# A change to a kernel

A Trainium2 kernel in Tile. Each change is traced through the code before it is run; then its result is given, and at the end why.

## The inputs

From the reference program:

~~~python
D_MODEL = 1024
BATCH = 1
SEQ = 512
DEPTH = 2
GRID_W = 64
CTX_LEN = 256
N_EVEN = (DEPTH + 1) // 2
N_ODD = DEPTH // 2
N_SUB = 3
D_FF = 2816
HEAD_DIM = 64
NA_HEADS = 12
NA_WIN_ROWS = 8
NA_WIN_COLS = 16
NA_QCOL_BLOCK = 16
NA_KCOL_BLOCK = 32
NA_W = NA_HEADS * HEAD_DIM
FNET_GROUPS = 4
FNET_GROUP_DIM = 64
FNET_W = FNET_GROUPS * FNET_GROUP_DIM
IN_EVEN = 3 * NA_W + FNET_W
MIX_EVEN = NA_W + FNET_W
GQA_Q_HEADS = 8
GQA_KV_HEADS = 2
GQA_Q_W = GQA_Q_HEADS * HEAD_DIM
GQA_KV_W = GQA_KV_HEADS * HEAD_DIM
SGU_GROUPS = 4
SGU_CHUNK = 128
SGU_GROUP_DIM = 128
SGU_W = SGU_GROUPS * SGU_GROUP_DIM
IN_ODD = GQA_Q_W + 2 * GQA_KV_W + 2 * SGU_W
MIX_ODD = GQA_Q_W + SGU_W
Q_BLOCK = 128
ROPE_THETA = 10000.0
EPS = 1e-6
NEG_INF = -1e30
kernel_name = "hybrid_natten_fnet_gqa_sgu_macaron_dit"
_drawn_inputs = setup_inputs
def setup_inputs(seed: int = 0) -> dict:
    key = jax.random.key(seed)
    ks = jax.random.split(key, 20)
    D = D_MODEL
    def nrm(k, shape, scale):
        return jax.random.normal(k, shape, jnp.float32) * scale
    return {
        "x": nrm(ks[0], (BATCH, SEQ, D), 1.0),
        "c": nrm(ks[1], (BATCH, D), 1.0),
        "ctx": nrm(ks[2], (BATCH, CTX_LEN, D), 1.0),
        "c_ctx": nrm(ks[3], (D,), 1.0),
        "norm_g": 1.0 + nrm(ks[4], (DEPTH, N_SUB, D), 0.02),
        "w_mod": nrm(ks[5], (DEPTH, D, N_SUB * 3 * D), 0.5 * D ** -0.5),
        "b_mod": nrm(ks[6], (DEPTH, N_SUB * 3 * D), 0.02),
        "ffn_w_gu": nrm(ks[7], (DEPTH, 2, D, 2 * D_FF), D ** -0.5),
        "ffn_w_down": nrm(ks[8], (DEPTH, 2, D_FF, D), D_FF ** -0.5),
        "w_in_ab": nrm(ks[9], (N_EVEN, D, IN_EVEN), D ** -0.5),
        "w_out_ab": nrm(ks[10], (N_EVEN, MIX_EVEN, D), MIX_EVEN ** -0.5),
        "qk_g_a": 1.0 + nrm(ks[11], (N_EVEN, 2, HEAD_DIM), 0.02),
        "rpb_a": nrm(ks[12], (N_EVEN, NA_HEADS, 2 * NA_WIN_ROWS - 1, 2 * NA_WIN_COLS - 1), 0.05),
        "w_in_cd": nrm(ks[13], (N_ODD, D, IN_ODD), D ** -0.5),
        "w_out_cd": nrm(ks[14], (N_ODD, MIX_ODD, D), MIX_ODD ** -0.5),
        "qk_g_d": 1.0 + nrm(ks[15], (N_ODD, 2, HEAD_DIM), 0.02),
        "v_g_c": 1.0 + nrm(ks[16], (N_ODD, SGU_W), 0.02),
        "w_s_c": nrm(ks[17], (N_ODD, SGU_GROUPS, SGU_CHUNK, SGU_CHUNK), SGU_CHUNK ** -0.5),
        "b_s_c": 1.0 + nrm(ks[18], (N_ODD, SGU_GROUPS, SGU_CHUNK), 0.02),
    }
def setup_inputs(seed=0):
    import zlib
    import numpy as np
    out = dict(_drawn_inputs(seed))
    spreads = {}
    factors = {'ctx': 2.768,
     'norm_g': 6.658,
     'qk_g_a': 8.0,
     'rpb_a': 26.195,
     'qk_g_d': 23.169,
     'v_g_c': 37.985,
     'b_s_c': 40.829}
    for name, (base, spread) in spreads.items():
        noise = np.random.default_rng([zlib.crc32(name.encode()), seed]).standard_normal(out[name].shape)
        drawn = base * np.exp(spread * noise) if base else spread * noise
        out[name] = __import__('jax').numpy.asarray(drawn.astype(out[name].dtype))
    for name, factor in factors.items():
        out[name] = (out[name] * factor).astype(out[name].dtype)
    return out
~~~

## The kernel

This version passes the check below. Parts that the changes do not touch are left out, as marked.

~~~python
import math
from contextlib import ExitStack
import concourse.bass as bass
import concourse.tile as tile
from concourse import mybir
from concourse._compat import with_exitstack
from concourse.masks import make_identity
F32 = mybir.dt.float32
F32R = mybir.dt.float32r
BF16 = mybir.dt.bfloat16
AF = mybir.ActivationFunctionType
ALU = mybir.AluOpType
AX = mybir.AxisListType
PSUM = bass.MemoryType.PSUM
DRAM = bass.MemoryType.DRAM
P = 128
D = 1024
KT = D // P
S = 512
# ... lines 20 to 30 stand in the diff
KEY0 = (0, 64, 192, 256)
LAT = (0, S)
CT = (S, CTX)
LA, LB = (0, 256), (256, 256)
@with_exitstack
def hybrid_backbone_kernel(ctx: ExitStack, tc: tile.TileContext, A: dict, out: bass.AP, stop=None):
    nc = tc.nc
    V, ACT, PE, POOL = nc.vector, nc.scalar, nc.tensor, nc.gpsimd
    const = ctx.enter_context(tc.tile_pool(name="const", bufs=1))
    big = ctx.enter_context(tc.tile_pool(name="big", bufs=1))
    sm = ctx.enter_context(tc.tile_pool(name="sm", bufs=2))
    wraw = ctx.enter_context(tc.tile_pool(name="wraw", bufs=2))
    pp = ctx.enter_context(tc.tile_pool(name="pp", bufs=4, space=PSUM))
    dram = ctx.enter_context(tc.tile_pool(name="dram", bufs=1, space=DRAM))
    def bank():
        return pp.tile([P, 512], F32, tag="ps", name="ps", bufs=4)
    def bank2():
        return pp.tile([P, 1024], F32, tag="pb", name="pb", bufs=2)
# ... lines 49 to 51 left out
    POOL.memset(ones, 1.0)
# ... lines 53 to 57 left out
    hh = big.tile([P, KT, T], F32R, tag="hh", name="hh")
    hl = big.tile([P, KT, T], F32R, tag="hl", name="hl")
    st = {"x": big.tile([P, KT, T], F32, tag="x", name="x")}
# ... lines 61 to 65 left out
    def load_constants():
        for l, name in enumerate(("ab", "cd")):
            g = const.tile([P, 2], F32, name="gq" + name)
            nc.gpsimd.dma_start(g, A["gqk_" + name])
            V.tensor_scalar(g[:, 0:1], g[:, 0:1], HD ** -0.5, None, ALU.mult)
            cst["g", l] = g
        cst["sel", 0] = const_r("sel_ab", [P, 2, 4])
        cst["bsel", 0] = const_r("bsel_ab", [36, 2, P])
        cst["sel", 1] = const_r("sel_cd", [P, 5, 10])
        cst["bsel", 1] = const_r("bsel_cd", [42, 5, P])
        cst["rot"] = const_r("rot", [P, P])
    def vec_index(col0):
        return 1 if col0 >= S else 0
    pending = []
    def pump(n=1):
        for _ in range(n):
            if pending:
                try:
                    next(pending[0])
                except StopIteration:
                    pending.pop(0)
    def drain():
        while pending:
            pump()
    def load_silc(mp):
        silc = mp.tile([P, 2, D], F32, tag="silc", name="silc", bufs=1)
# ... lines 92 to 106 stand in the diff
        for v in vecs:
            md = mod[:, l, v, m0 + k0:m0 + k1]
            V.tensor_tensor(md, md, bmod[:, l, m0 + k0:m0 + k1], op=ALU.add)
            if kind == 1:
                V.scalar_tensor_tensor(gsc[:, v, l * 3 + s, k0:k1], md, 1.0, ng[:, l * 3 + s, k0:k1], ALU.add, ALU.mult)
            if kind == 2:
                V.tensor_scalar(hgt[:, v, l * 3 + s, k0:k1], md, 0.5 if s != 1 else 1.0, None, ALU.mult)
# ... lines 114 to 123 stand in the diff
    def sqrt_table():
        d = sm.tile([P, 1], F32, tag="warm", name="warm")
        ACT.activation(d, ones[:, 0:1], AF.Sqrt)
    def rsqrt_newton(y, v, pool, shape, tag):
        t = pool.tile(shape, F32, tag=tag, name=tag)
        ACT.activation(y, v, AF.Sqrt)
        V.reciprocal(y, y)
        V.tensor_tensor(t, y, y, op=ALU.mult)
        V.tensor_tensor(t, t, v, op=ALU.mult)
        V.tensor_scalar(t, t, -0.5, 1.5, ALU.mult, ALU.add)
        V.tensor_tensor(y, y, t, op=ALU.mult)
    class Norm:
        def __init__(self, c0, n, l, s):
            self.c0, self.n, self.l, self.s = c0, n, l, s
            self.acc = sm.tile([P, 512], F32, tag="nacc", name="nacc", bufs=2)
        def add(self, kt):
            xs = st["x"][:, kt, self.c0:self.c0 + self.n]
            if kt == 0:
                ACT.activation(self.acc[:, :self.n], xs, AF.Square)
            else:
                sq = sm.tile([P, 512], F32, tag="t2", name="t2")
                ACT.activation(sq[:, :self.n], xs, AF.Square)
                V.tensor_tensor(self.acc[:, :self.n], self.acc[:, :self.n], sq[:, :self.n], op=ALU.add)
        def sums(self):
            nt = self.n // P
            ps = bank()
            for i in range(nt):
                PE.matmul(ps[:, i:i + 1], self.acc[:, i * P:(i + 1) * P], ones[:, 0:1], start=True, stop=True)
            ms = sm.tile([P, 4], F32, tag="ms", name="ms")
            V.tensor_scalar(ms[:, :nt], ps[:, :nt], 1.0 / D, EPS, ALU.mult, ALU.add)
            y = sm.tile([P, 4], F32, tag="ry", name="ry")
            rsqrt_newton(y[:, :nt], ms[:, :nt], sm, [P, nt], "rt")
            self.dg = sm.tile([P, 512], F32, tag="t2", name="t2")
            V.tensor_tensor(self.dg[:, :self.n].rearrange("p (a b) -> p a b", a=nt), ident[:, None, :].broadcast_to([P, nt, P]),
                            y[:, :nt, None].broadcast_to([P, nt, P]), op=ALU.mult)
        def spread(self):
            self.rb = bank()
            PE.matmul(self.rb[:, :self.n], ones, self.dg[:, :self.n], start=True, stop=True)
        def tile(self, kt):
            c0, n, l, s = self.c0, self.n, self.l, self.s
            v = vec_index(c0)
            t = sm.tile([P, 512], F32, tag="t2", name="t2")
            V.scalar_tensor_tensor(t[:, :n], st["x"][:, kt, c0:c0 + n], gsc[:, v, l * 3 + s, kt:kt + 1], self.rb[:, :n], ALU.mult, ALU.mult)
            sh = mod[:, l, v, s * 24 + kt:s * 24 + kt + 1]
            hi = hh[:, kt, c0:c0 + n]
            ACT.activation(hi, t[:, :n], AF.Identity, bias=sh)
            V.scalar_tensor_tensor(hl[:, kt, c0:c0 + n], t[:, :n], sh, hi, ALU.add, ALU.subtract)
        def steps(self, w0=1, w1=2):
            for _ in range(w0):
                yield
            self.sums()
            for _ in range(w1):
                yield
            self.spread()
            for kt in range(KT):
                self.tile(kt)
    def wsplit(pool, r, bufs, tag="w"):
        n = r.shape[-1]
        h = pool.tile([P, n], F32R, tag=tag + "h", name="wh", bufs=bufs)
        lo = pool.tile([P, n], F32R, tag=tag + "l", name="wl", bufs=bufs)
        ACT.copy(h, r)
        V.tensor_tensor(lo, r, h, op=ALU.subtract)
        return h, lo
    def wload(src, n=2048, parts=2):
        r = wraw.tile([P, 2048], F32, tag="wr", name="wr")
        nc.sync.dma_start(r[:, :n], src)
        return [r[:, i * n // parts:(i + 1) * n // parts] for i in range(parts)]
    def by_k(w, k=KT):
        h, lo = (a.rearrange("p (k c) -> p k c", k=k) for a in w)
        return [(h[:, i], lo[:, i]) for i in range(k)]
    def mm3(o, wh, wl, rh, rl, start, stop):
        PE.matmul(o, wh, rh, start=start, stop=False)
        PE.matmul(o, wh, rl, start=False, stop=False)
        PE.matmul(o, wl, rh, start=False, stop=stop)
    def mmh(o, w, kt, cs, c0, n, start, stop):
        mm3(o, w[kt][0][:, cs], w[kt][1][:, cs], hh[:, kt, c0:c0 + n], hl[:, kt, c0:c0 + n], start, stop)
# ... lines 200 to 334 stand in the diff
                ACT.copy(ah[:, :n_all], sg[:, :n_all])
                V.tensor_tensor(al[:, :n_all], sg[:, :n_all], ah[:, :n_all], op=ALU.subtract)
                return ah, al
            def activate(b, cb):
                sg = fp.tile([P, T], F32, tag="sg", name="sg", bufs=1)
                for c0, n, g, u in [(0, S, b[0], b[1])] + ([(S, CTX, cb[:, :CTX], cb[:, CTX:])] if with_ctx else []):
                    ACT.activation(sg[:, c0:c0 + n], g, AF.Silu)
                    V.tensor_tensor(sg[:, c0:c0 + n], sg[:, c0:c0 + n], u, op=ALU.mult)
                return finish(sg)
            def mmg(o, w, kt, c0, n, start, stop):
                mm3(o, w[0], w[1], hh[:, kt, c0:c0 + n], hl[:, kt, c0:c0 + n], start, stop)
            def gu_ctx(w):
                cb = bank()
                for j in range(2):
                    for kt in range(KT):
# ... lines 350 to 408 stand in the diff
                POOL.tensor_tensor(f3, a11, a21, op=ALU.subtract)
                POOL.tensor_tensor(a21, a21, a22, op=ALU.add)
                s1 = put(a21)
                POOL.tensor_tensor(a11, a21, a11, op=ALU.subtract)
                s2 = put(a11)
                POOL.tensor_tensor(a12, a12, a11, op=ALU.subtract)
                s4 = put(a12)
# ... lines 416 to 432 stand in the diff
                bb = bank2()
# ... lines 434 to 446 stand in the diff
                p7 = bank()[:, :nh]
                product(p7, s3, *tb[2])
                V.tensor_tensor(u2, p7, u2, op=ALU.add)
                V.tensor_tensor(x5, x5, u2, op=ALU.add)
                V.tensor_tensor(sg[:, H2], sg[:, H2], x5, op=ALU.mult)
                p4 = bank()[:, :nh]
                product(p4, w22, *tb[3])
# ... lines 454 to 469 stand in the diff
                def down(dt, w, c0, n):
                    po = bank()
                    for i in range(nf):
                        cs = slice(i * P, i * P + P)
                        mm3(po[:, :n], w[0][:, cs], w[1][:, cs], acts[i][0][:, c0:c0 + n], acts[i][1][:, c0:c0 + n], i == 0, i == nf - 1)
                    residual(po[:, :n], dt, c0, n, l, s)
                    pump()
                    if norms:
                        nm = norms[vec_index(c0)]
                        nm.add(dt)
                        if dt == KT - 1:
                            pending.append(nm.steps(2, 4) if c0 == 0 else nm.steps(1, 3))
                    elif last:
                        nc.sync.dma_start(out[:, dt], st["x"][:, dt, :S])
                ws = []
                order = [(b, q) for b in range(KT) for q in (LAT, CT)]
                if last:
                    order = [(b, q) for q in (LAT, CT) for b in range(KT)]
                for b, q in order:
# ... lines 489 to 497 stand in the diff
        nl = Norm(*LAT, 0, 0)
# ... lines 499 to 531 stand in the diff
            if kt == 3:
                nctx.sums()
            if kt == 4:
                nctx.spread()
            for k in ((), (), (), (), (0, 1), (2, 3), (4, 5), (6, 7))[kt]:
# ... lines 537 to 543 stand in the diff
            if c0 + w > width:
                continue
            o = rows[:sel.shape[-1], c0:c0 + w]
            sq = sm.tile([P, 512], F32, tag="nacc", name="nacc", bufs=2)
            ACT.activation(sq[:, :w], q[:, c0:c0 + w], AF.Square)
            sh = sm.tile([P, 512], F32R, tag="t2", name="sqh")
            sl = ap.tile([P, 512], F32R, tag="sql", name="sql", bufs=1)
            V.tensor_copy(sh[:, :w], sq[:, :w])
            V.tensor_tensor(sl[:, :w], sq[:, :w], sh[:, :w], op=ALU.subtract)
            PE.matmul(o, sel, sh[:, :w], start=f, stop=False)
            PE.matmul(o, sel, sl[:, :w], start=False, stop=e)
    def rows_inverse(ap, nrow, nrow_c, e, rows, rr):
        parts = []
        used = 0
        for c0, w, n in ((0, S, nrow), (S, CTX, nrow_c)):
            parts.append((c0, w, n, used, used + n * w // e))
            used += n * w // e
        rs = ap.tile([nrow, T], F32, tag="rows", name="rows", bufs=1)
        v = ap.tile([used, e], F32, tag="cv", name="cv", bufs=1)
        if nrow_c < nrow:
            POOL.memset(rs[:, S:], 0.0)
        for c0, w, n, p0, p1 in parts:
            V.tensor_scalar(rs[:n, c0:c0 + w], rows[:n, c0:c0 + w], 1.0 / HD, EPS, ALU.mult, ALU.add)
            nc.sync.dma_start(v[p0:p1], rs[:n, c0:c0 + w].rearrange("r (i e) -> r i e", e=e))
        y = ap.tile([used, e], F32, tag="cy", name="cy", bufs=1)
        rsqrt_newton(y, v, ap, [used, e], "ct")
        for c0, w, n, p0, p1 in parts:
# ... lines 571 to 577 left out
    def transpose(o, p, n):
        for c in range(n):
            PE.transpose(out=o[:, c * P:(c + 1) * P], in_=p[:, c * P:(c + 1) * P], identity=ident)
# ... lines 581 to 587 left out
    def weave(main, filler, share):
        done = 0.0
# ... lines 590 to 598 left out
        for _ in filler:
            pass
    def out_proj(att, wname, l, with_ctx, next_sub):
# ... lines 602 to 607 left out
        norms = [Norm(*q, *next_sub) for q in streams]
        lag = 3
        order = []
# ... lines 611 to 616 left out
        with tc.tile_pool(name="outp%d" % l, bufs=1, reuse_waits="tile") as op:
            ws = []
            for d, q in order:
# ... lines 620 to 622 left out
                po = bank()
# ... lines 624 to 630 left out
    def mixer_even():
        xd = dram.tile([P, KT, T], F32, name="xd")
        with tc.tile_pool(name="mix0", bufs=1, reuse_waits="tile") as mp:
            att = [None] * KT
            def k3(dt):
                return mp.tile([P, T], dt, tag="k3", name="k3", bufs=15)
            with tc.tile_pool(name="in0", bufs=1, reuse_waits="tile") as ip:
# ... lines 638 to 645 left out
                b2 = bank2()
# ... lines 647 to 651 left out
                drain()
# ... lines 653 to 671 left out
                def qk_norm(t):
                    rs = qk_raw[t]
                    rows = bank2()
# ... lines 675 to 708 left out
                for b in range(3):
                    b2 = bank2()
                    banks = [b2[:, :512], b2[:, 512:], bank()]
                    for hf, r in enumerate(wload(A["wv_ab"][b])):
                        w = split(r, 4)
                        for i in range(NTT):
                            o = banks[i // 2][:, (i % 2) * 256:(i % 2) * 256 + 256]
                            ts = slice(i * P, i * P + P)
                            for k in range(4):
                                kt = hf * 4 + k
                                first = hf == 0 and k == 0 and i % 2 == 0
# ... lines 720 to 726 left out
                drain()
# ... lines 728 to 731 left out
                def fourier():
                    cs_h, cs_l = wsplit(ip, wload(A["dft_c"], 256, 1)[0], 1, tag="dft")
                    fw = wload(A["wf_ab"])
                    for g in range(2):
# ... lines 736 to 747 left out
                        for i0 in (0, 3):
                            po = bank2()
# ... lines 750 to 776 left out
                fill = filler()
                def attention():
# ... lines 779 to 785 left out
                    def stage_s(u):
# ... lines 787 to 790 left out
                            keep[t] = (sm.tile([P, 512], F32, tag="nacc", name="al", bufs=2).rearrange("p (a b) -> p a b", a=4), ip.tile([P, 2, P], F32, tag="ac", name="ac", bufs=1))
# ... lines 792 to 796 left out
                            keep[t, a] = [ip.tile([P, 6], F32, tag="sums", name="sums", bufs=2), None, None]
                        sums = keep[t, a][0]
                        ps = bank()
                        s = sm.tile([P, 512], F32, tag="t2", name="t2")
# ... lines 801 to 880 left out
    def mixer_odd():
        with tc.tile_pool(name="mix1", bufs=1, reuse_waits="tile") as mp:
            att = [None] * KT
            def k2(dt):
                return mp.tile([P, S], dt, tag="k2", name="k2", bufs=16)
            with tc.tile_pool(name="in1", bufs=1, reuse_waits="tile") as ip:
# ... lines 887 to 892 left out
                b2 = bank2()
# ... lines 894 to 898 left out
                drain()
                raws = []
                rows = None
                for n in range(6):
# ... lines 903 to 920 left out
                    if n == 1:
                        val = ip.tile([P, NTT, P], F32, name="val")
                        rows = bank2()
# ... lines 924 to 939 left out
                bs = ip.tile([P, 4, P], F32, name="bs")
# ... lines 941 to 944 left out
                def qk_norm():
# ... lines 946 to 949 left out
                    for i, q in enumerate([ktile] + qt):
# ... lines 951 to 956 left out
                        th = ip.tile([P, S], F32R, tag="sqh", name="sqh", bufs=1)
                        tl = ip.tile([P, S], F32R, tag="sql", name="sql", bufs=1)
# ... lines 959 to 964 left out
                        t2 = sm.tile([P, S], F32, tag="nacc", name="nacc", bufs=2)
# ... lines 966 to 976 left out
                def sgu(g, tails):
                    ru, rs = wload(A["wus_cd"][g])
# ... lines 979 to 984 left out
                    u = sm.tile([P, S], F32, tag="t2", name="u")
                    ACT.activation(u, pu, AF.Gelu_apprx_tanh)
                    ws = split(rs)
# ... lines 988 to 992 left out
                    sv = sm.tile([P, S], F32, tag="t2", name="sv")
# ... lines 994 to 996 left out
                def sgu_tail(g, sv, u):
# ... lines 998 to 1001 left out
                    vt = sm.tile([P, 512], F32, tag="nacc", name="vt", bufs=2).rearrange("p (a b) -> p a b", a=4)
# ... lines 1003 to 1008 left out
                    vn = sm.tile([P, 512], F32, tag="nacc", name="vn", bufs=2).rearrange("p (a b) -> p a b", a=4)
# ... lines 1010 to 1013 left out
                    po = bank()
                    for n in range(4):
                        PE.matmul(po[:, n * P:(n + 1) * P], vn[:, n], wsT[:, g], start=True, stop=True)
                    m = sm.tile([P, 512], F32, tag="nacc", name="m", bufs=2).rearrange("p (a b) -> p a b", a=4)
# ... lines 1018 to 1032 left out
                def attention():
# ... lines 1034 to 1044 left out
                            keep[t, a] = [ip.tile([P, 4], F32, tag="sums", name="sums", bufs=2), None]
# ... lines 1046 to 1065 left out
                    def stage_p(u):
# ... lines 1067 to 1071 left out
                        sums, po = keep[t, a]
# ... lines 1073 to 1085 left out
                    for i in range(nu + 2):
# ... lines 1087 to 1089 left out
                        if i >= 2:
                            stage_p(units[i - 2])
                            if late:
                                stage_o(late.pop())
                            if units[i - 2][1:] == (1, 3):
                                late.append(units[i - 2][0])
# ... lines 1096 to 1099 left out
                    stage_o(late.pop())
                pending.append(qk_norm())
                tails = []
                for _ in sgu_all((0, 1), tails):
                    pump()
                drain()
                def filler():
                    yield from sgu_all((2, 3), tails)
                    while tails:
                        step(tails)
                        yield 0.5
                weave(attention(), filler(), 0.25)
            out_proj(att, "wout_cd", 1, False, (1, 2))
    LC = (0, 1)
    def dump(w):
# ... lines 1115 to 1138 stand in the diff
        return np.ascontiguousarray(a)
    def lat(a):
        return a.reshape(8, 8, 8, -1).transpose(1, 0, 2, 3).reshape(512, -1)
    def blocks(w, n):
        k, m = w.shape
        return c(w.reshape(k // 128, 128, m // n, n).transpose(2, 1, 0, 3).reshape(m // n, 128, -1))
    def pairs(b):
        m, p, n = b.shape
        return c(b.reshape(m // 2, 2, p, n).transpose(0, 2, 1, 3).reshape(m // 2, p, 2 * n))
    o = {}
    xt = np.concatenate([lat(i["x"][0]), i["ctx"][0]], axis=0).T
    o["xT"] = c(xt.reshape(8, 128, 768).transpose(1, 0, 2))
    o["cb"] = c(np.broadcast_to(np.stack([i["c"][0], i["c_ctx"]])[None], (128, 2, 1024)))
# ... lines 1152 to 1170 stand in the diff
    o["wqk_ab"] = c(qk.transpose(3, 2, 0, 1, 4).reshape(6, 128, 2048))
    wv = wi[:, 1536:2304].reshape(2, 4, 128, 3, 256)
    o["wv_ab"] = c(wv.transpose(3, 2, 0, 1, 4).reshape(3, 128, 2048))
    o["wf_ab"] = pairs(blocks(wi[:, 2304:], 128))[0]
    o["wout_ab"] = pairs(blocks(i["w_out_ab"][0], 128))
    o["gqk_ab"] = c(np.concatenate([i["qk_g_a"][0], i["qk_g_a"][0]], axis=1).T)
    sel = np.zeros((128, 2, 4), np.float32)
    for a in range(2):
        for h in range(2):
            sel[h * 64:h * 64 + 64, a, 2 * a + h] = 1
    o["sel_ab"] = sel
# ... lines 1182 to 1186 left out
    for n, j in enumerate((0, 1, 3)):
        qcol = (16 * j + np.arange(2)[:, None, None] * 8 + c8[None, None, :] + 0 * r8[None, :, None]).reshape(-1)
        qrow = (0 * np.arange(2)[:, None, None] + 0 * c8[None, None, :] + r8[None, :, None]).reshape(-1)
        k0 = (0, 8, 24, 32)[j]
        kcol = (k0 + np.arange(4)[:, None, None] * 8 + c8[None, None, :] + 0 * r8[None, :, None]).reshape(-1)
        krow = (0 * np.arange(4)[:, None, None] + 0 * c8[None, None, :] + r8[None, :, None]).reshape(-1)
# ... lines 1193 to 1202 left out
    cs = np.zeros((128, 256))
# ... lines 1204 to 1216 left out
    order = [h for t in range(4) for h in (t, t + 4)]
# ... lines 1218 to 1249 left out
def kernel(stop=None, **inputs):
# ... lines 1251 to 1265 left out
~~~

## The check

Each version is built for the chip and then run in the instruction-level simulator with its race detector on. The run must end, and the outputs must be finite and agree with the reference within bounds. A version can fail by a data race, a semaphore race, a deadlock, NaN or inf, wrong values, a read of memory that it has not written, or a refusal by the build. The simulator fills memory that was never written with NaN and refuses most reads of bytes that still belong to an earlier tile. Tile gives a tile its slot at its first write; tiles of one tag take their slots in the order in which the code first writes them, while other ready work may be reordered; a deadlock over slots is found when the kernel is built.

## Change 1, to the kernel above

~~~diff
--- before.py
+++ after.py
@@ -20,11 +20,9 @@
 CTX = 256
 T = S + CTX
 NTT = T // P
-CHUNKS = (4, 4, 4, 4, 2, 4)
-CHUNKS_S = (3, 3, 3, 3, 3, 3, 2, 2)
-NSLOT = 8
+CHUNKS = (3, 3, 3, 3, 3, 3, 2, 2)
 NACT = 3
-NDIRECT = 4
+NDIRECT = (6, 3, 3, 3)
 HD = 64
 EPS = 1e-6
 NA = 768
@@ -92,15 +90,13 @@
         nc.sync.dma_start(silc, A["cb"])
         ACT.activation(silc, silc, AF.Silu)
         return silc
-    def mod_tile(mp, silc, l, m, vecs):
-        w = mp.tile([P, D], F32, tag="wm", name="wm", bufs=3)
-        nc.sync.dma_start(w, A["wmod"][l, m])
+    def mod_row(w, silc, l, m, vecs):
         for v in vecs:
             if v == 1:
                 POOL.tensor_tensor(w, w, silc[:, v], op=ALU.mult)
                 ACT.activation(w, w, AF.Copy, accum_out=mod[:, l, v, m:m + 1])
                 continue
-            junk = mp.tile([P, D], BF16, tag="junk", name="junk", bufs=1)
+            junk = sm.tile([P, D], BF16, tag="t2", name="junk")
             V.tensor_tensor_reduce(junk, w, silc[:, v], 1.0, 0.0, ALU.mult, ALU.add, mod[:, l, v, m:m + 1])
     def mod_finish(l, s, kind, vecs, k0=0, k1=8):
         m0 = s * 24 + kind * 8
@@ -114,10 +110,14 @@
     def mod_jobs(items):
         jobs = []
         for (l, s, kind, vecs) in items:
-            for kt in range(8):
-                def job(mp, silc, l=l, s=s, kind=kind, vecs=vecs, kt=kt):
-                    mod_tile(mp, silc, l, s * 24 + kind * 8 + kt, vecs)
-                    if kt == 7:
+            for kt in range(0, 8, 2):
+                def job(silc, l=l, s=s, kind=kind, vecs=vecs, kt=kt):
+                    m = s * 24 + kind * 8 + kt
+                    w = wraw.tile([P, 2, D], F32, tag="wr", name="wm")
+                    nc.sync.dma_start(w, A["wmod"][l, m:m + 2].rearrange("m p d -> p m d"))
+                    for i in range(2):
+                        mod_row(w[:, i], silc, l, m + i, vecs)
+                    if kt == 6:
                         mod_finish(l, s, kind, vecs)
                 jobs.append(job)
         return jobs
@@ -200,135 +200,41 @@
     def residual(ps_ap, dt, c0, n, l, s):
         xs = st["x"][:, dt, c0:c0 + n]
         V.scalar_tensor_tensor(xs, ps_ap, hgt[:, vec_index(c0), l * 3 + s, dt:dt + 1], xs, ALU.mult, ALU.add)
-    GATE, UP = slice(0, P), slice(P, 2 * P)
     def ffn(l, f, with_ctx, jobs=(), next_sub=None, opening=False):
         s = 0 if f == 0 else 2
         fi = l * 2 + f
         jobs = list(jobs)
         n_all = T if with_ctx else S
-        with tc.tile_pool(name=f"ffn{fi}", bufs=2, reuse_waits="tile") as fp:
-            def load_gu(ft):
-                return sum((by_k(wsplit(fp, r, 6), 4) for r in wload(A["wgu"][fi, ft])), [])
-            def activate(b, cb):
-                sg = fp.tile([P, T], F32, tag="sg", name="sg", bufs=1)
-                for c0, n, g, u in [(0, S, b[0], b[1])] + ([(S, CTX, cb[:, :CTX], cb[:, CTX:])] if with_ctx else []):
-                    ACT.activation(sg[:, c0:c0 + n], g, AF.Silu)
-                    V.tensor_tensor(sg[:, c0:c0 + n], sg[:, c0:c0 + n], u, op=ALU.mult)
-                ah = fp.tile([P, T], F32R, tag="ah", name="ah", bufs=4)
-                al = fp.tile([P, T], F32R, tag="al", name="al", bufs=4)
-                ACT.copy(ah[:, :n_all], sg[:, :n_all])
-                V.tensor_tensor(al[:, :n_all], sg[:, :n_all], ah[:, :n_all], op=ALU.subtract)
-                return ah, al
-            def gu_ctx(w):
-                cb = bank()
-                for o, cs in ((cb[:, :CTX], GATE), (cb[:, CTX:], UP)):
-                    for kt in range(KT):
-                        mmh(o, w, kt, cs, S, CTX, kt == 0 and cs is GATE, kt == KT - 1 and cs is UP)
-                return cb
-            def gu(ft):
-                w = load_gu(ft)
-                b2 = bank2()
-                b = (b2[:, :512], b2[:, 512:])
-                for o, cs in zip(b, (GATE, UP)):
-                    for kt in range(KT):
-                        mmh(o, w, kt, cs, 0, S, kt == 0, kt == KT - 1)
-                return activate(b, gu_ctx(w) if with_ctx else None)
-            def lead(ws, each=None):
-                b2 = [bank2(), bank2()]
-                bs = [(b[:, :512], b[:, 512:]) for b in b2] + [(bank(), bank())]
-                parts = [LAT] if with_ctx else [LA, LB]
-                for i, (c0, n) in enumerate(parts):
-                    for kt in range(KT):
-                        if each is not None:
-                            each(kt)
-                        for w, b in zip(ws, bs):
-                            for o, cs in zip(b, (GATE, UP)):
-                                mmh(o[:, c0:c0 + n], w, kt, cs, c0, n, kt == 0 and i == 0, kt == KT - 1 and i == len(parts) - 1)
-                        pump()
-                drain()
-                return [activate(b, gu_ctx(w) if with_ctx else None) for w, b in zip(ws, bs)]
-            acts0 = []
-            silc = None
-            if opening:
-                acts0 = start_up(fp, lead)
-            else:
-                acts0 = lead([load_gu(ft) for ft in range(3)])
-            if opening:
-                load_constants()
-            if jobs:
-                silc = load_silc(fp)
-            per = max(8, -(-len(jobs) // 15))
-            def some_jobs():
-                for _ in range(per):
-                    if jobs:
-                        jobs.pop(0)(fp, silc)
-            ft = len(acts0)
-            queue = list(acts0)
-            for ci, nf in enumerate(CHUNKS):
-                while len(queue) < nf:
-                    queue.append(gu(ft))
-                    ft += 1
-                    some_jobs()
-                acts, queue = queue[:nf], queue[nf:]
-                last = ci == len(CHUNKS) - 1
-                norms = {}
-                if last and next_sub is not None:
-                    sqrt_table()
-                    norms = {0: Norm(*LAT, *next_sub), 1: Norm(*CT, *next_sub)}
-                def down(blk, w, c0, n):
-                    wh, wl = w
-                    for j in range(2):
-                        po = bank()
-                        for i in range(nf):
-                            cs = slice(i * 256 + j * P, i * 256 + j * P + P)
-                            mm3(po[:, :n], wh[:, cs], wl[:, cs], acts[i][0][:, c0:c0 + n], acts[i][1][:, c0:c0 + n], i == 0, i == nf - 1)
-                        dt = blk * 2 + j
-                        residual(po[:, :n], dt, c0, n, l, s)
-                        pump()
-                        if norms:
-                            nm = norms[vec_index(c0)]
-                            nm.add(dt)
-                            if dt == KT - 1:
-                                pending.append(nm.steps(2, 4) if c0 == 0 else nm.steps(1, 3))
-                        elif last:
-                            nc.sync.dma_start(out[:, dt], st["x"][:, dt, :S])
-                ws = []
-                order = [(b, q) for b in range(4) for q in (LAT, CT)]
-                if last:
-                    order = [(b, q) for q in (LAT, CT) for b in range(4)]
-                for b, q in order:
-                    if q is CT and not with_ctx:
-                        continue
-                    if q is LAT and b % 2 == 0:
-                        ws += [wsplit(fp, r, 6) for r in wload(A["wdn%d" % ci][fi, b // 2], 512 * nf)]
-                    down(b, ws[b], *q)
-            while jobs:
-                jobs.pop(0)(fp, silc)
-    def ffn_s(l, f, with_ctx, next_sub=None):
-        s = 0 if f == 0 else 2
-        fi = l * 2 + f
-        n_all = T if with_ctx else S
         nh = n_all // 2
         H1, H2 = slice(0, nh), slice(nh, n_all)
         TOP, BOT = slice(0, 4), slice(4, 8)
-        with tc.tile_pool(name=f"ffn{fi}", bufs=2, reuse_waits="tile") as fp:
+        nslot = 6 if jobs else 8
+        with tc.tile_pool(name=f"ffn{fi}", bufs=1, reuse_waits="tile") as fp:
             def slot():
-                return (fp.tile([P, 512], F32R, tag="wh", name="wh", bufs=NSLOT), fp.tile([P, 512], F32R, tag="wl", name="wl", bufs=NSLOT))
-            def put(src):
-                h, lo = slot()
+                return (fp.tile([P, 512], F32R, tag="wh", name="wh", bufs=nslot), fp.tile([P, 512], F32R, tag="wl", name="wl", bufs=nslot))
+            def tt(dt=F32R):
+                return fp.tile([P, 4 * nh], dt, tag="tt", name="tt", bufs=8)
+            def lead_slots():
+                ws = [slot() for _ in range(nslot)]
+                per = 4 * nh // 512
+                parts = []
+                for _ in range(-(-2 * (12 - nslot) // per)):
+                    t = tt()
+                    parts += [t[:, i * 512:(i + 1) * 512] for i in range(per)]
+                ws += [(parts[2 * i], parts[2 * i + 1]) for i in range(12 - nslot)]
+                return [ws[4 * i:4 * i + 4] for i in range(3)]
+            def fill(w, src, eng=V):
+                h, lo = w
                 n = src.shape[-1]
                 ACT.copy(h[:, :n], src)
-                V.tensor_tensor(lo[:, :n], src, h[:, :n], op=ALU.subtract)
-                return h, lo
+                eng.tensor_tensor(lo[:, :n], src, h[:, :n], op=ALU.subtract)
+                return w
+            def put(src):
+                return fill(slot(), src)
             def k4(w):
                 return [tuple(a.rearrange("p (k c) -> p k c", k=4)[:, i] for a in w) for i in range(4)]
-            def load_gu(*fts):
-                rs = [wload(A["wgs"][fi - 1, ft], 2048, 4) for ft in fts]
-                ws = [[] for _ in fts]
-                for i in (0, 2):
-                    for r, w in zip(rs, ws):
-                        w += list(zip(k4(put(r[i])), k4(put(r[i + 1]))))
-                return ws
+            def lead_k(w):
+                return [tuple(tuple(a[:, (kt % 2) * 256 + j * P:(kt % 2) * 256 + j * P + P] for a in w[kt // 2]) for j in range(2)) for kt in range(KT)]
             def finish(sg):
                 ah = fp.tile([P, T], F32R, tag="ah", name="ah", bufs=NACT)
                 al = fp.tile([P, T], F32R, tag="al", name="al", bufs=NACT)
@@ -350,59 +256,61 @@
                         mmg(cb[:, j * CTX:(j + 1) * CTX], w[kt][j], kt, S, CTX, kt == 0 and j == 0, kt == KT - 1 and j == 1)
                 return cb
             def gu(ft):
-                w, = load_gu(ft)
+                g0, u0, g1, u1 = (k4(put(a)) for a in wload(A["wgs"][fi, ft - 3], 2048, 4))
+                w = list(zip(g0 + g1, u0 + u1))
                 b2 = bank2()
                 b = (b2[:, :512], b2[:, 512:])
                 for j in range(2):
                     for kt in range(KT):
                         mmg(b[j], w[kt][j], kt, 0, S, kt == 0, kt == KT - 1)
                     pump()
-                r = activate(b, gu_ctx(w) if with_ctx else None)
-                pump()
-                return r
-            def lead(ws):
-                bs = [(b[:, :512], b[:, 512:]) for b in (bank2(), bank2())]
+                return activate(b, gu_ctx(w) if with_ctx else None)
+            def lead(ws, each=None):
+                bs = [(b[:, :512], b[:, 512:]) for b in (bank2(), bank2())] + [(bank(), bank())]
                 parts = [LAT] if with_ctx else [LA, LB]
                 for i, (c0, n) in enumerate(parts):
                     for kt in range(KT):
+                        if each is not None:
+                            each(kt)
                         for w, b in zip(ws, bs):
                             for j in range(2):
                                 mmg(b[j][:, c0:c0 + n], w[kt][j], kt, c0, n, kt == 0 and i == 0, kt == KT - 1 and i == len(parts) - 1)
                         pump()
                 drain()
-                return [activate(b, gu_ctx(w) if with_ctx else None) for w, b in zip(ws, bs)]
+                return [activate(b, gu_ctx(w) if with_ctx else None) for w, b in list(zip(ws, bs))[::-1]][::-1]
             tb = []
             def combos():
-                th = [fp.tile([P, 4, nh], F32R, name="th%d" % i, bufs=1) for i in range(4)]
-                tl = [fp.tile([P, 4, nh], F32R, name="tl%d" % i, bufs=1) for i in range(4)]
-                tb.extend(zip(th, tl))
                 def tmp(tag):
                     return sm.tile([P, 512], F32, tag=tag, name="tsum", bufs=2)[:, :nh]
                 def done(i, k, t):
-                    ACT.copy(th[i][:, k], t)
-                    V.tensor_tensor(tl[i][:, k], t, th[i][:, k], op=ALU.subtract)
+                    ACT.copy(tb[i][0][:, k], t)
+                    V.tensor_tensor(tb[i][1][:, k], t, tb[i][0][:, k], op=ALU.subtract)
+                def sums(e, o, first, *terms):
+                    op = ALU.subtract
+                    e.tensor_tensor(o, first[0], terms[0][0], op=op)
+                    e.tensor_tensor(o, o, terms[0][1], op=op)
+                    e.tensor_tensor(o, o, first[1], op=ALU.add)
+                for _ in range(4):
+                    tb.append(tuple(tt().rearrange("p (k c) -> p k c", k=4) for _ in range(2)))
+                bl = [[[(hh[:, kt, q], hl[:, kt, q]) for q in (H1, H2)] for kt in (k, k + 4)] for k in range(4)]
                 for k in range(4):
-                    b11, b12, b21, b22 = ((hh[:, kt, q], hl[:, kt, q]) for kt in (k, k + 4) for q in (H1, H2))
+                    (b11, b12), (b21, b22) = bl[k]
                     a = tmp("nacc")
-                    V.tensor_tensor(a, b12[0], b11[0], op=ALU.subtract)
-                    V.tensor_tensor(a, a, b11[1], op=ALU.subtract)
-                    V.tensor_tensor(a, a, b12[1], op=ALU.add)
+                    sums(V, a, b12, b11)
+                    done(0, k, a)
                     b = tmp("t2")
                     V.tensor_tensor(b, b22[0], a, op=ALU.subtract)
-                    done(0, k, a)
                     V.tensor_tensor(b, b, b22[1], op=ALU.add)
-                    a = tmp("nacc")
-                    V.tensor_tensor(a, b, b21[0], op=ALU.subtract)
                     done(1, k, b)
-                    V.tensor_tensor(a, a, b21[1], op=ALU.subtract)
-                    done(3, k, a)
                     b = tmp("t2")
-                    POOL.tensor_tensor(b, b22[0], b12[0], op=ALU.subtract)
-                    POOL.tensor_tensor(b, b, b12[1], op=ALU.subtract)
-                    POOL.tensor_tensor(b, b, b22[1], op=ALU.add)
+                    sums(POOL, b, b22, b12)
                     done(2, k, b)
+                for k in range(4):
+                    b = tmp("nacc")
+                    sums(POOL, b, [x[:, k] for x in tb[1]], bl[k][1][0])
+                    done(3, k, b)
             def gu_w(ft):
-                a11, a21, a12, a22 = wload(A["wgs"][fi - 1, ft], 2048, 4)
+                a11, a21, a12, a22 = wload(A["wgs"][fi, ft - 3], 2048, 4)
                 w11 = put(a11)
                 w12 = put(a12)
                 f3 = fp.tile([P, 512], F32, tag="s3", name="s3", bufs=1)
@@ -416,17 +324,16 @@
                 s3 = put(f3)
                 w22 = put(a22)
                 def product(o, w, bh, bl):
-                    wk = k4(w)
-                    for k in range(4):
-                        mm3(o, wk[k][0], wk[k][1], bh[:, k], bl[:, k], k == 0, k == 3)
-                def tmp():
-                    return sm.tile([P, 512], F32, tag="nacc", name="u", bufs=2)[:, :nh]
+                    for k, wk in enumerate(k4(w)):
+                        mm3(o, wk[0], wk[1], bh[:, k], bl[:, k], k == 0, k == 3)
+                def tmp(tag):
+                    return sm.tile([P, 512], F32, tag=tag, name="u", bufs=2)[:, :nh]
                 ba = bank2()
                 p1, p2 = ba[:, :nh], ba[:, 512:512 + nh]
                 product(p1, w11, hh[:, TOP, H1], hl[:, TOP, H1])
                 product(p2, w12, hh[:, BOT, H1], hl[:, BOT, H1])
                 sg = fp.tile([P, T], F32, tag="sg", name="sg", bufs=1)
-                x1 = sm.tile([P, 512], F32, tag="t2", name="x1")[:, :nh]
+                x1 = tmp("t2")
                 ACT.copy(x1, p1)
                 V.tensor_tensor(sg[:, H1], p2, x1, op=ALU.add)
                 ACT.activation(sg[:, H1], sg[:, H1], AF.Silu)
@@ -434,13 +341,13 @@
                 p5, p6 = bb[:, :nh], bb[:, 512:512 + nh]
                 product(p5, s1, *tb[0])
                 product(p6, s2, *tb[1])
-                u2 = tmp()
+                u2 = tmp("nacc")
                 V.tensor_tensor(u2, p6, x1, op=ALU.add)
-                x5 = sm.tile([P, 512], F32, tag="t2", name="x5")[:, :nh]
+                x5 = tmp("t2")
                 ACT.copy(x5, p5)
                 p3 = bank()[:, :nh]
                 product(p3, s4, hh[:, BOT, H2], hl[:, BOT, H2])
-                u4 = tmp()
+                u4 = tmp("nacc")
                 V.tensor_tensor(u4, u2, x5, op=ALU.add)
                 V.tensor_tensor(sg[:, H2], p3, u4, op=ALU.add)
                 ACT.activation(sg[:, H2], sg[:, H2], AF.Silu)
@@ -454,16 +361,41 @@
                 V.tensor_tensor(u2, u2, p4, op=ALU.subtract)
                 V.tensor_tensor(sg[:, H1], sg[:, H1], u2, op=ALU.mult)
                 return finish(sg)
-            queue = lead(load_gu(0, 1))
-            combos()
-            ft = 2
-            for ci, nf in enumerate(CHUNKS_S):
+            silc = load_silc(fp) if jobs else None
+            rows = [tt(F32)[:, :D] for _ in range(4)] if opening else None
+            ws = lead_slots()
+            if opening:
+                queue = start_up(rows, silc, ws, lead_k, fill, lead)
+                load_constants()
+            else:
+                for i in range(3):
+                    r = wload(A["wgl"][fi, i], 2048, 4)
+                    for w, a in zip(ws[i], r):
+                        fill(w, a)
+                queue = lead([lead_k(w) for w in ws])
+            ndirect = NDIRECT[fi]
+            if ndirect == 3:
+                combos()
+            ft = 3
+            def some_jobs(n):
+                for _ in range(n):
+                    if jobs:
+                        jobs.pop(0)(silc)
+            if opening:
+                some_jobs(4)
+            per = -(-len(jobs) // 16)
+            for ci, nf in enumerate(CHUNKS):
                 while len(queue) < nf:
-                    queue.append((gu if ft < NDIRECT else gu_w)(ft))
+                    queue.append((gu if ft < ndirect else gu_w)(ft))
                     ft += 1
+                    if ft == ndirect:
+                        combos()
+                    some_jobs(per)
                 acts, queue = queue[:nf], queue[nf:]
-                last = ci == len(CHUNKS_S) - 1
+                last = ci == len(CHUNKS) - 1
                 norms = {}
+                if last:
+                    some_jobs(len(jobs))
                 if last and next_sub is not None:
                     sqrt_table()
                     norms = {0: Norm(*LAT, *next_sub), 1: Norm(*CT, *next_sub)}
@@ -489,9 +421,11 @@
                     if q is CT and not with_ctx:
                         continue
                     if q is LAT and b % 4 == 0:
-                        ws += [put(r) for r in wload(A["wds%d" % ci][fi - 1, b // 4], 512 * nf, 4)]
+                        for r in wload(A["wdn%d" % ci][fi, b // 4], 512 * nf, 4 if nf > 2 else 2):
+                            w = put(r)
+                            ws += [w] if nf > 2 else [[a[:, i * 256:(i + 1) * 256] for a in w] for i in range(2)]
                     down(b, ws[b], *q)
-    def start_up(fp, lead):
+    def start_up(rows, silc, slots, lead_k, fill, lead):
         x = st["x"]
         nc.sync.dma_start(ng, A["ng"])
         nc.sync.dma_start(bmod, A["bmod"])
@@ -499,33 +433,25 @@
         for kt in range(KT):
             nc.sync.dma_start(x[:, kt, :S], A["xT"][:, kt, :S])
             nl.add(kt)
-        silc = load_silc(fp)
         sqrt_table()
         for kt in range(KT):
             nc.sync.dma_start(x[:, kt, S:], A["xT"][:, kt, S:])
         nl.sums()
         nl.spread()
-        nw = 3
-        ws = []
-        for _ in range(nw):
-            w = []
-            for _ in range(2):
-                w += by_k([fp.tile([P, 1024], F32R, tag="w" + q, name="w0", bufs=6) for q in "hl"], 4)
-            ws.append(w)
         nctx = Norm(*CT, 0, 0)
         def each(kt):
             for kind in (1, 0):
-                mod_tile(fp, silc, 0, kind * 8 + kt, (0, 1))
+                m = kind * 8 + kt
+                w = rows[(2 * kt + kind) % 4]
+                nc.sync.dma_start(w, A["wmod"][0, m])
+                mod_row(w, silc, 0, m, (0, 1))
                 mod_finish(0, 0, kind, (0,), kt, kt + 1)
             r = wraw.tile([P, 2048], F32, tag="wr", name="wr")
-            for i in range(nw):
-                nc.sync.dma_start(r[:, i * 256:(i + 1) * 256], A["wgu"][0, i, :, kt * 256:(kt + 1) * 256])
+            for i in range(3):
+                nc.sync.dma_start(r[:, i * 256:(i + 1) * 256], A["wgl"][0, i, :, kt * 256:(kt + 1) * 256])
             nl.tile(kt)
-            for i in range(nw):
-                ri = r[:, i * 256:(i + 1) * 256]
-                h, lo = ws[i][kt]
-                ACT.copy(h, ri)
-                (POOL if i == 0 else V).tensor_tensor(lo, ri, h, op=ALU.subtract)
+            for i in range(3):
+                fill([a[:, (kt % 2) * 256:(kt % 2) * 256 + 256] for a in slots[i][kt // 2]], r[:, i * 256:(i + 1) * 256], POOL if i == 0 else V)
             if kt == 2:
                 for k in range(KT):
                     nctx.add(k)
@@ -537,7 +463,7 @@
                 for kind in (1, 0):
                     mod_finish(0, 0, kind, (1,), k, k + 1)
                 nctx.tile(k)
-        return lead(ws, each)
+        return lead([lead_k(w) for w in slots], each)
     FULL = slice(0, P)
     def head_rms(ap, q, sel, width, rows, first, last):
         for (c0, w), f, e in zip((LAT, CT), first, last):
@@ -1115,24 +1041,23 @@
         drain()
         for kt in range(KT):
             nc.sync.dma_start(out[:, kt, :w], st["x"][:, kt, :w])
-    ffn(0, 0, True, mod_jobs([(0, 0, 2, LC)] + [(0, s, k, LC) for s in (1, 2) for k in (1, 0, 2)]
-                             + [(1, 0, k, LC) for k in (1, 0, 2)] + [(1, 1, k, LC) for k in (1, 0)] + [(1, 1, 2, (0,))]
-                             + [(1, 2, k, (0,)) for k in (1, 0, 2)]), (0, 1), opening=True)
+    ffn(0, 0, True, mod_jobs([(0, 0, 2, LC)] + [(0, s, k, LC) for s in (1, 2) for k in (1, 0, 2)]), (0, 1), opening=True)
     if stop == "ffn0":
         return dump(T)
     mixer_even()
     if stop == "mix0":
         return dump(T)
-    ffn_s(0, 1, True, (1, 0))
+    ffn(0, 1, True, mod_jobs([(1, 0, k, LC) for k in (1, 0, 2)] + [(1, 1, k, LC) for k in (1, 0)] + [(1, 1, 2, (0,))]
+                             + [(1, 2, k, (0,)) for k in (1, 0, 2)]), (1, 0))
     if stop == "ffn1":
         return dump(T)
-    ffn_s(1, 0, True, (1, 1))
+    ffn(1, 0, True, (), (1, 1))
     if stop == "ffn2":
         return dump(T)
     mixer_odd()
     if stop == "mix1":
         return dump(S)
-    ffn_s(1, 1, False)
+    ffn(1, 1, False)
 def _layout(i):
     import numpy as np
     def c(a):
@@ -1152,19 +1077,13 @@
     o["ng"] = c(i["norm_g"].reshape(6, 8, 128).transpose(2, 0, 1))
     o["wmod"] = c(i["w_mod"].transpose(0, 2, 1).reshape(2, 3, 3, 8, 128, 1024).reshape(2, 72, 128, 1024))
     o["bmod"] = c(i["b_mod"].reshape(2, 72, 128).transpose(2, 0, 1))
-    gu = i["ffn_w_gu"].reshape(4, 8, 128, 2, 22, 128)
-    o["wgu"] = c(gu[:1].transpose(0, 4, 2, 1, 3, 5).reshape(1, 22, 128, 2048))
-    gus = i["ffn_w_gu"][:, :].reshape(4, 2, 4, 128, 2, 22, 128)[1:]
-    o["wgs"] = c(gus.transpose(0, 5, 3, 1, 4, 2, 6).reshape(3, 22, 128, 2048))
-    dn = i["ffn_w_down"].reshape(4, 22, 128, 4, 256)
+    gu = i["ffn_w_gu"].reshape(4, 2, 4, 128, 2, 22, 128)
+    o["wgl"] = c(gu[..., :3, :].transpose(0, 5, 3, 1, 2, 4, 6).reshape(4, 3, 128, 2048))
+    o["wgs"] = c(gu[..., 3:, :].transpose(0, 5, 3, 1, 4, 2, 6).reshape(4, 19, 128, 2048))
+    dn = i["ffn_w_down"].reshape(4, 22, 128, 2, 4, 128)
     f0 = 0
     for k, nf in enumerate(CHUNKS):
-        o["wdn%d" % k] = c(dn[:1, f0:f0 + nf].reshape(1, nf, 128, 2, 2, 256).transpose(0, 3, 2, 4, 1, 5).reshape(1, 2, 128, nf * 512))
-        f0 += nf
-    f0 = 0
-    for k, nf in enumerate(CHUNKS_S):
-        d2 = dn[1:, f0:f0 + nf].reshape(3, nf, 128, 2, 4, 128)
-        o["wds%d" % k] = c(d2.transpose(0, 3, 2, 4, 1, 5).reshape(3, 2, 128, nf * 512))
+        o["wdn%d" % k] = c(dn[:, f0:f0 + nf].transpose(0, 3, 2, 4, 1, 5).reshape(4, 2, 128, nf * 512))
         f0 += nf
     wi = i["w_in_ab"][0]
     qk = np.stack([wi[:, :768], wi[:, 768:1536]], 0).reshape(2, 8, 128, 6, 128)
~~~

### Trace

1. Diff in order.
- Constants: one `CHUNKS = (3, 3, 3, 3, 3, 3, 2, 2)`, `NDIRECT = (6, 3, 3, 3)`, `NSLOT` gone.
- `mod_row` takes its row tile from the caller; `junk` moves to `sm` tag "t2".
- `mod_jobs` loads two rows per job into `wraw` tag "wr".
- The two FFN functions merge. Tags: "wh"/"wl" with `nslot` 6 or 8, "tt" with 8.
- `lead` takes three column tiles, the third in two "ps" banks, and activates in reverse.
- `combos` is reordered and rebuilds its fourth operand from `tb[1]`.
- `gu_w`: index `ft - 3`, temporaries by tag.
- Job pumping, down weights for `nf == 2`, and `start_up` with `rows` and `slots`.
- Calls, and layouts "wgl", "wgs", "wdn".

2. Space. With jobs, per partition: "wh"/"wl" 6·2·2048 = 24576, silc 8192, "tt" 8·1536·4 = 49152, sg 3072, ah/al 3·2·3072 = 18432, s3 2048; sum 105472. The old `ffn_s` pool held 8·2·2048 + 8·6144 + 3072 + 18432 + 2048 = 105472. Without jobs the new sum is again 105472, and for `with_ctx` False "tt" shrinks. The outer pools gain nothing: `junk` is 1024·2 = 2048 bytes, the size of a "t2" tile, and `[P, 2, D]` F32 is 8192, the size of "wr". The peak matches the old peak byte for byte.

3. Is "tt" oversubscribed in the opening? `rows` takes 4. With nh = 384, `per = 1536 // 512 = 3`; 12−6 = 6 pairs need 12 parts, so 4 tiles. Total 8 of 8. `combos` then asks for 8 more, but at `ft == 6`, after `lead` has read its last weight and `rows` its last product. For fi 1, also nslot 6, 4 are taken; for fi 2, 4 pairs give ceil(8/3) = 3; for fi 3, nh = 256, per 2, 4 tiles. Each later `combos` follows the lead's matmuls and `gu_ctx` in the code, and those need nothing from `combos`. No cycle.

4. Row rotation: `rows[(2 * kt + kind) % 4]` gives 1,0 at kt 0; 3,2 at kt 1; 1,0 at kt 2; 3,2 at kt 7. The DMA into a row at kt 2 follows the POOL and ACT accesses of kt 0 on the same tile, which Tile's history orders. `w` is written by DMA before V reads it; POOL's in-place product comes after V's read.

5. Can "t2" lock up now that `junk` is there? At kt 3 `nctx.sums()` writes `dg`, held until `nctx.spread()` at kt 4. Between them come two junks (only v = 0 makes one) and `nl.tile(4)`'s `t`. Even if the second junk must have `dg`'s slot, it waits for the spread matmul, which needs only `ones`, `dg` and a bank; PE work ahead of it is kt 3's, whose operands precede these junks on V. No loop. In `gu_w`, x1 and x5 have their last reads before `some_jobs` runs.

6. PSUM banks. "ps" has 4, "pb" 2 double tiles. Opening: `nl.rb` 1, the lead's third pair 2, then `nctx.sums`' bank released and followed by `nctx.rb`: peak 4. `nl.rb`'s last reader is `nl.tile(7)`, issued before kt 7's matmuls. `gu_ctx`'s `cb` comes after `drain()`, with both rb's done, and reversed activation frees the "ps" pair first. In later FFNs: 2 lead banks plus at most one old rb and one new sums or rb, 4. In `lead` with LA, LB, start comes only at i = 0; the Trainium skill's PSUM page says start clears the whole bank's bits and a later write without it overwrites clear elements, so LB's columns start fresh.

7. `gu_w` puts w11, w12, s1, s2, s4, s3, w22: seven at least, against nslot 6. Does the seventh hang? Its copy waits for w11's release, after p1. p1 needs hh, w11 and a "pb" tile whose earlier readers stand before it on ACT and V. None depends on w22, which p4 reads last. It only delays. w12 is freed the same way by p2.

8. Down weights. nf = 3: four slots of 384 columns per load; the second load at b = 4 reuses slots after b 0–3 finish. nf = 2: `wload(..., 1024, 2)` gives two 512-wide parts, each split into two 256-column blocks of nf·128; eight blocks take 4 slots, so the last chunk's LAT-then-CT order fits in 6. The "ah" ring is 3, and no chunk exceeds 3; chunk 1's tiles wait only for chunk 0's downs.

9. Layouts. "wgl" transpose(0,5,3,1,2,4,6): fi, ft, p, half, k, gate/up, c, so column kt·256 + j·128 + c. `lead_k` reads slot kt//2 at `(kt % 2) * 256 + j * P`: kt 0 gives 0 and 128; kt 3 gives slot 1 at 256 and 384; kt 7 slot 3. `each` loads `kt * 256` for three i, 768 columns, and fills the same places; the non-opening path splits 2048 in four 512 parts, matching. "wgs" yields half0 gate, half0 up, half1 gate, half1 up, which `gu` unpacks as g0, u0, g1, u1 and `gu_w` as a11, a21, a12, a22. ft 3..21 maps to 0..18 of 19. "wdn" is the former "wds" order for all four.

10. `combos` arithmetic. `bl[k]` is ((b11,b12),(b21,b22)). tb0 = b12−b11, tb1 = b22−tb0, tb2 = b22−b12: the former values. tb3 = tb1h − b21h − b21l + tb1l, formerly from the unrounded b; the change is the rounding left in the low half. All POOL operands are SBUF. Each `tb[1]` element is written in its k pass before the last loop reads `tb[1]`. With ndirect 3 it runs once, since ft becomes 4 at the next test; with 6 it runs once after gu 3, 4, 5, before `gu_w(6)`. hh is rewritten only by next-sub norms, after all gate/up work.

11. Job timing. FFN 0: 7 items · 4 = 28; `some_jobs(4)` finishes (0,0,2), so hgt exists before the first down. The other 24 go 2 per trip, done after 12 of 19, before `Norm` for (0,1). FFN 1: 36 jobs, 3 per trip, done after 12; (1,0) is ready before its norms, and gate (0,2) came from FFN 0. `mod_finish` at kt 6 follows rows 6 and 7. Eight CT downs give 8 pumps; `steps(2, 4)` finishes on the 7th, so LAT's hh is written before the next lead.

12. Remaining risk: FFN 0 now uses the seven-product form from tile 6 on, with hi/lo splits keeping the error near that of the other FFNs; unseen lines might still name `GATE` or `mod_tile`, which nothing printed shows. The riskiest new access is `combos` taking all eight "tt" slots after `rows` and lead parts; it is closed by standing after `lead` and at `ft == 6`. The forecast is a pass.

Verdict before the run: it passes the check (chance of passing: 83 in 100).

### Result

The version passed the check.

## Why change 1 passed

A near version deadlocked:

~~~text
DeadlockException: Deadlock detected!
Tile wr_5669 (needed by I-5670, InstDMACopy from kernel.py::189) is waiting for a slot of tag 'wr' (without tag= or offset=, a tile's tag is its name) of pool 'wraw' (bufs=2); all of that tag's slots are held by wr_5452, wr_5659.
Tile wh_5462 (needed by I-5464, InstTensorCopy from kernel.py::229) is waiting for a slot of tag 'wh' (without tag= or offset=, a tile's tag is its name) of pool 'ffn0' (bufs=6); all of that tag's slots are held by wh_5394, wh_5398, wh_5402, wh_5406, wh_5454, wh_5458.
If the tiles on a line above must be live at the same time, raise bufs= for their tag or give some of them another tag.
[cut]
~~~

From that version to this one:

~~~diff
--- before.py
+++ after.py
@@ -363,7 +363,8 @@
                 return finish(sg)
             silc = load_silc(fp) if jobs else None
+            rows = [tt(F32)[:, :D] for _ in range(4)] if opening else None
             ws = lead_slots()
             if opening:
-                queue = start_up(tt, silc, ws, lead_k, fill, lead)
+                queue = start_up(rows, silc, ws, lead_k, fill, lead)
                 load_constants()
             else:
@@ -421,7 +422,9 @@
                         continue
                     if q is LAT and b % 4 == 0:
-                        ws += [put(r) for r in wload(A["wdn%d" % ci][fi, b // 4], 512 * nf, 4)]
+                        for r in wload(A["wdn%d" % ci][fi, b // 4], 512 * nf, 4 if nf > 2 else 2):
+                            w = put(r)
+                            ws += [w] if nf > 2 else [[a[:, i * 256:(i + 1) * 256] for a in w] for i in range(2)]
                     down(b, ws[b], *q)
-    def start_up(tt, silc, slots, lead_k, fill, lead):
+    def start_up(rows, silc, slots, lead_k, fill, lead):
         x = st["x"]
         nc.sync.dma_start(ng, A["ng"])
@@ -440,5 +443,5 @@
             for kind in (1, 0):
                 m = kind * 8 + kt
-                w = tt(F32)[:, :D]
+                w = rows[(2 * kt + kind) % 4]
                 nc.sync.dma_start(w, A["wmod"][0, m])
                 mod_row(w, silc, 0, m, (0, 1))
~~~

The easiest place to break is the last down projection of a call with jobs, where `nslot` is 6. For the last chunk the order becomes `[(b, q) for q in (LAT, CT) for b in range(KT)]`. All eight weight blocks must therefore stay live from their LAT use to their CT use. In this version `4 if nf > 2 else 2` makes each load two 512-wide parts when `nf` is 2, and each part is cut into two 256-column blocks. Eight blocks take four "wh" slots.

The near version always cut four parts: four slots per load, eight for the two loads, against six. Its message matches: six "wh" tiles are held (likely four of the first load and two of the second), and `wh_5462` is refused. LAT block 6 lacks its weight. CT block 0 would free a slot, but its `po` stands later under the same "ps" tag, and tiles of one tag are first written in code order. The "wr" line likely follows: `wr_5452` cannot be released while its parts are uncopied.

Chunk 6 also has `nf` 2, but there each block is used for LAT and CT in succession, so slots return. The rule comes from the message and the code: tiles needed at once must fit the tag's slots.

On a chip. No chip run of this version is shown, and a pass in the simulator leaves that open.

The trace in hindsight. The forecast was right. Step 8 decided it: eight blocks in four slots, so the last chunk's LAT-then-CT order fits in 6. Its count agrees with the message, where six slots did not hold the tiles of four-part loads. Step 12 named `combos` taking all eight "tt" slots as the riskiest access; the near version's printed message names the "wh" slots instead, a place that step 8 had already closed. Step 12 left a doubt on unprinted lines, leftover uses of `GATE` or `mod_tile`; the pass settles it for this check. The near version's `tt(F32)` rows do not appear in its message, which is cut, so whether they would also fail is not shown.

To carry over. When a tag's slots are cut, count the tiles alive at once in the loop order that keeps them longest, here the last chunk, where all eight weight blocks wait for a second pass. Count slots per load, not columns.
